# A change to a kernel

A Trainium2 kernel in raw Bass. Each change is traced through the code before it is run; then its result is given, and at the end why.

## The inputs

From the reference program:

~~~python
D_MODEL = 1024
BATCH = 1
SEQ = 256
DEPTH = 2
GRID_W = 64
CTX_LEN = 256
LN_EPS = 1e-5
D_CONV = 512
CONV_WIDTH = 31
N_Q_HEADS = 8
N_KV_HEADS = 2
HEAD_DIM = 64
WINDOW = 128
BLOCK = 128
ROPE_BASE = 10000.0
D_ATTN = N_Q_HEADS * HEAD_DIM
D_KV = N_KV_HEADS * HEAD_DIM
N_MLSTM_HEADS = 4
MLSTM_HEAD_DIM = 128
D_MLSTM = N_MLSTM_HEADS * MLSTM_HEAD_DIM
CHUNK = 64
N_GATE_COLS = 2 * 2 * N_MLSTM_HEADS
N_BRANCHES = 3
IN_SPLITS = (2 * D_CONV, D_ATTN, D_KV, D_KV, D_MLSTM, D_MLSTM, D_MLSTM, D_MLSTM, N_GATE_COLS, N_BRANCHES * D_MODEL)
D_IN = 2 * D_CONV + D_ATTN + 2 * D_KV + 4 * D_MLSTM + N_GATE_COLS + N_BRANCHES * D_MODEL
N_EXPERTS = 16
N_GROUPS = 4
EXPERTS_PER_GROUP = N_EXPERTS // N_GROUPS
TOP_K = 2
D_EXPERT = 512
kernel_name = "hybrid_conv_swa_mlstm_moe_dit"
_drawn_inputs = setup_inputs
def setup_inputs(seed: int = 0) -> dict:
    key = jax.random.key(seed)
    ks = iter(jax.random.split(key, 40))
    f32 = jnp.float32
    def nrm(shape, scale):
        return jax.random.normal(next(ks), shape, f32) * scale
    D = D_MODEL
    beta = (8.0 * DEPTH) ** -0.25
    f_bias = jnp.linspace(3.0, 6.0, N_MLSTM_HEADS, dtype=f32)
    ig_b = nrm((DEPTH, 2, N_MLSTM_HEADS), 0.1)
    fg_b = f_bias + nrm((DEPTH, 2, N_MLSTM_HEADS), 0.1)
    return {
        "x": nrm((BATCH, SEQ, D), 1.0),
        "c": nrm((BATCH, D), 1.0),
        "ctx": nrm((BATCH, CTX_LEN, D), 1.0),
        "c_ctx": nrm((D,), 1.0),
        "ln_in_g": 1.0 + nrm((D,), 0.02),
        "ln_in_b": nrm((D,), 0.02),
        "w_router": nrm((D, N_EXPERTS), D ** -0.5),
        "b_router": nrm((N_EXPERTS,), 0.01),
        "w_mod": nrm((DEPTH, D, 6 * D), D ** -0.5),
        "b_mod": nrm((DEPTH, 6 * D), 0.02),
        "w_in": nrm((DEPTH, D, D_IN), D ** -0.5),
        "conv_w": nrm((DEPTH, CONV_WIDTH, D_CONV), CONV_WIDTH ** -0.5),
        "conv_b": nrm((DEPTH, D_CONV), 0.02),
        "conv_ln_g": 1.0 + nrm((DEPTH, D_CONV), 0.02),
        "conv_ln_b": nrm((DEPTH, D_CONV), 0.02),
        "w_a_out": nrm((DEPTH, D_CONV, D), D_CONV ** -0.5),
        "attn_sink": nrm((DEPTH, N_Q_HEADS), 0.5),
        "w_b_out": nrm((DEPTH, D_ATTN, D), D_ATTN ** -0.5),
        "mlstm_gate_b": jnp.stack([ig_b, fg_b], axis=2),
        "mlstm_norm_g": 1.0 + nrm((DEPTH, D_MLSTM), 0.02),
        "w_c_out": nrm((DEPTH, D_MLSTM, D), D_MLSTM ** -0.5),
        "w_out": nrm((DEPTH, D, D), beta * D ** -0.5),
        "ln1_g": 1.0 + nrm((DEPTH, D), 0.02),
        "ln1_b": nrm((DEPTH, D), 0.02),
        "moe_w_gu": nrm((DEPTH, N_EXPERTS, D, 2 * D_EXPERT), D ** -0.5),
        "moe_w_dn": nrm((DEPTH, N_EXPERTS, D_EXPERT, D), beta * D_EXPERT ** -0.5),
        "ln2_g": 1.0 + nrm((DEPTH, D), 0.02),
        "ln2_b": nrm((DEPTH, D), 0.02),
    }
def setup_inputs(seed=0):
    import zlib
    import numpy as np
    out = dict(_drawn_inputs(seed))
    spreads = {}
    factors = {'conv_b': 6.042,
     'conv_ln_g': 7.382,
     'conv_ln_b': 8.0,
     'attn_sink': 22.82,
     'mlstm_norm_g': 7.351}
    for name, (base, spread) in spreads.items():
        noise = np.random.default_rng([zlib.crc32(name.encode()), seed]).standard_normal(out[name].shape)
        drawn = base * np.exp(spread * noise) if base else spread * noise
        out[name] = __import__('jax').numpy.asarray(drawn.astype(out[name].dtype))
    for name, factor in factors.items():
        out[name] = (out[name] * factor).astype(out[name].dtype)
    return out
~~~

## The kernel

This version passes the check below. Parts that the changes do not touch are left out, as marked.

~~~python
from contextlib import ExitStack
import numpy as np
import concourse.bass as bass
from concourse import mybir
F32 = mybir.dt.float32
ALU = mybir.AluOpType
ACT = mybir.ActivationFunctionType
AX_X = mybir.AxisListType.X
P = 128
D = 1024
KD = D // P
DEPTH = 2
S_LAT, S_CTX = 256, 256
T = S_LAT + S_CTX
# ... lines 15 to 22 left out
FT = DE // P
# ... lines 24 to 30 left out
BANKS = 8
ROTATED = 7
MOD_BANK = 7
CAP = P // 4
QUAD = P // CAP
NX = KD + FT
MAX_BLOCKS = 48
# ... lines 38 to 51 left out
def attention_steps(layer):
    return len(attention_pairs(layer)) + 3
def key_range(qt):
    return (0, T) if qt < S_LAT // P else (S_LAT, T)
MOD_GROUPS = [
# ... lines 57 to 64 stand in the diff
MOD_AT = 2 * max(len(group) for group in MOD_GROUPS) - 2
FIRST_K = (2, 3, 0, 1)
BRANCH_A = [[(kind, 2 * c + g) for g in range(2)] for c in range(CT // 2) for kind in ("val", "gate")]
OPENED = BRANCH_A[0] + BRANCH_A[1]
def mod_group(m, u):
    return next(g for g, group in enumerate(MOD_GROUPS) if (m, u) in group)
def halves_to(g):
    return sum(len(halves) for halves in MOD_HALVES[:g + 1])
def gate_groups(layer):
    return (2,) if layer == 0 else (3, 4)
# ... lines 75 to 81 stand in the diff
def mod_at(layer, *spot):
    return MOD_SPREAD.get(spot, []) if layer == 0 else []
BRANCHES = ("bga", "bgb", "bgc")
SPREAD_GATES = [[(b, j) for j in range(layer + 1) for b in BRANCHES] for layer in range(DEPTH)]
SPREAD_KEPT = [1, 2]
# ... lines 87 to 99 left out
def spread_copies(layer, kind, i):
    done = []
    for group in range(len(SPREAD_GATES[layer]) // SPREAD_KEPT[layer]):
        last = (SPREAD_KEPT[layer] * (group + 1) - 1, KD - 1)
# ... lines 104 to 133 left out
STAGES = [
    ["values0", "values1", "band", "norm_g"] + [f"yab{x}" for x in range(4)] + [f"uT{x}" for x in range(4)]
    + [f"arena{x}" for x in range(4)] + ["told0", "told1", "rows"],
    ["context0", "context1", "values0", "values1", "band", "norm_g"] + [f"yab{x}" for x in range(4)]
    + ["arena2", "arena3"] + [f"uT{x}" for x in range(4)] + ["arena0", "arena1", "told0", "told1"],
# ... lines 139 to 144 stand in the diff
    name, fills = stage_of(layer, n), 0
    for l in range(layer + 1):
        parts = N_STAGED if l < layer else n + 1
        fills += sum(stage_of(l, x) == name for x in range(parts))
# ... lines 149 to 186 left out
def psum_order():
    order = [("c",), ("prep",)]
    order += [("tr1", 0, h, k) for h in range(2) for k in FIRST_K] + [("modt", 0)]
    for l in range(DEPTH):
        nt = token_tiles(l)
        order += [("tr1", l, 0, k) for k in range(KD // 2) if l]
        for kind, j in OPENED if l == 0 else []:
            order += [("modt", 1)] if (kind, j) == ("gate", 1) else []
            order += [(kind, l, j)]
# ... lines 196 to 202 stand in the diff
        order += [("mqk", l, t) for t in range(8)]
        order += [("mv", l, c, h) for c in range(2) for h in range(TT // 2)]
# ... lines 205 to 250 left out
def route_constants():
# ... lines 252 to 257 left out
    rows = [np.stack([token + 1, 2 * token + c + 1, 0 * token], 2).reshape(P, 3 * TT) for c in range(2)]
# ... lines 259 to 291 left out
def build(nc, a, out):
    order, place = psum_order()
    with ExitStack() as ctx:
        def sb(name, shape):
            return ctx.enter_context(nc.sbuf_tensor(name, shape, F32))
# ... lines 297 to 299 left out
        arena = sb("arena", [P, KD, T])
        upad = sb("upad", [P, CT, 2, S_LAT + 2 * PAD])
# ... lines 302 to 307 left out
        yab = sb("yab", [P, 8, T])
# ... lines 309 to 313 left out
        before = sb("before", [P, P])
# ... lines 315 to 319 left out
        cT = sb("cT", [P, KD, MOD_AT + 32])
        select = sb("select", [P, 32])
# ... lines 322 to 374 left out
        norm_rows = arena[0:32 * DEPTH, 4, 0:P]
        flat = arena[:, :, :].rearrange("p a b -> p (a b)")
        sq = flat[:, 0:CT * T].rearrange("p (a b) -> p a b", a=CT)
        grow = arena
        gate_sums = arena[:, 6, :]
# ... lines 380 to 386 stand in the diff
        o = 2 * TT * CAP
# ... lines 388 to 390 left out
        told = routing[:, o:o + 2 * TT * 3 * MAX_BLOCKS].rearrange("p (c t s b) -> p c t s b", c=2, t=TT, s=3)
# ... lines 392 to 402 left out
        table = routing[:, o:o + 3 * MAX_BLOCKS]
# ... lines 404 to 426 left out
        values = mv_tok[:, :, :, :].rearrange("p a b c -> p (a b c)")
        staging = {f"{name}{x}": buf[:, 2 * x:2 * x + 2, :].rearrange("p a b -> p (a b)")
# ... lines 429 to 440 left out
        g_rows = [qkT[:, 4:6, :].rearrange("p a b -> p (a b)"),
                  upad[:, :, :, :].rearrange("p a b c -> p (a b c)")[:, 0:D]]
        tri_buf = upad[:, :, :, :].rearrange("p a b c -> p (a b c)")[:, 0:2 * TT * P]\
            .rearrange("p (u s t) -> p u s t", u=2, s=TT)
        r_cover = convT[0:1, 0:2, :].rearrange("p a b -> p (a b)")[:, 0:MAX_BLOCKS * NE].rearrange("p (b e) -> p b e", e=NE)
        mod_rows = upad[:, :, :, :].rearrange("p a b c -> p (a b c)")[:, 2 * TT * P:2 * TT * P + 512]
        upad_flat = upad[:, :, :, :].rearrange("p a b c -> p (a b c)")
        probs_buf = [[upad_flat[:, 0:T], upad_flat[:, T:2 * T]], [arena[:, 4, :], arena[:, 7, :]]]
        rden_buf = upad_flat[:, 3 * T:3 * T + 2 * P]
        pT_buf = [convT[:, :, :], arena[:, 0:4, :]]
        router_rows = upad[:, :, :, :].rearrange("p a b c -> p (a b c)")[:, 2 * TT * P:2 * TT * P + T]
        hacc = convT[:, :, :].rearrange("p t (h d) -> p t h d", h=NH)
        hsq = arena[:, 0:TT, :].rearrange("p t (h d) -> p t h d", h=NH)
# ... lines 454 to 462 left out
        psum = [ctx.enter_context(nc.psum_tensor(f"psum{b}", [P, 512], F32)) for b in range(BANKS)]
        def sem(name):
            return ctx.enter_context(nc.semaphore(name))
        ready = [sem(f"psum_ready{b}") for b in range(ROTATED)]
        drained = [sem(f"psum_drained{b}") for b in range(ROTATED)]
        mod_used, mod_kept = sem("modulation_half_used"), sem("modulation_rows_kept")
# ... lines 469 to 502 left out
        quads_drained = [sem(f"quad_transposes_drained{i}") for i in range(2)]
# ... lines 504 to 506 left out
        down_drained = sem("block_down_drained")
# ... lines 508 to 513 stand in the diff
        us_stored = [sem(f"token_rows_stored{t}") for t in range(TT)]
        route_row_loaded, routed = sem("routing_constants_loaded"), sem("slot_rows_ready")
        y_stored = [sem(f"block_output_stored{u}") for u in range(2)]
        picked, counted, told_ready = sem("choices_ready"), sem("slots_ready"), sem("slots_told")
        first_told = sem("first_quad_told")
        to_token_ready, block_added = sem("block_to_token_ready"), sem("block_added_to_tokens")
        gathered = [sem(f"outputs_gathered{t}") for t in range(TT)]
        dve_chain, act_chain, out_sent = sem("dve_chain"), sem("act_chain"), sem("out_sent")
        def bank(*key):
            return psum[place[key][0]]
        def wait_ready(eng, *key):
            eng.wait_ge(ready[place[key][0]], place[key][1] + 1)
        def wait_bank(pe, *key):
            if place[key][1] > 0:
                pe.wait_ge(drained[place[key][0]], place[key][1])
        def wait_drained(eng, *key):
            eng.wait_ge(drained[place[key][0]], place[key][1] + 1)
        def maxima_of(l, i):
            return qkT[:, i % 4, :] if i in SENT_UNITS else bank("bm", l, i)
        def wait_maxima(eng, l, i):
            if i in SENT_UNITS:
                fills = [x for x in SENT_UNITS if x % 4 == i % 4]
                eng.wait_ge(maxima_loaded[i % 4], 16 * (l * len(fills) + fills.index(i) + 1))
# ... lines 537 to 549 left out
        quad_base = [sum(n_quads[:l]) for l in range(DEPTH)]
# ... lines 551 to 565 left out
        wmod = [a["w_mod"][l].rearrange("(k p) n -> p k n", p=P) for l in range(DEPTH)]
# ... lines 567 to 573 left out
        def slot_wide(s):
            return ring[:, s, :].rearrange("p (k n) -> p k n", k=4)
# ... lines 576 to 631 left out
        index = {key: n for n, (key, _, _) in enumerate(stream)}
        def slot_of(*key):
            return index[key] % NS
        def wait_slot(eng, *key):
            n = index[key]
            layers_before = sum(index[("expert", l, 0)] < n for l in range(DEPTH))
            eng.wait_ge(loaded[n % NS], 32 * (n // NS + 1 - layers_before))
        block = ctx.enter_context(nc.Block())
        setup, small, first_small, reloaded, taps = [], [], [], [], []
# ... lines 641 to 678 left out
        def _(sp):
            def load(key):
# ... lines 681 to 683 left out
                if kind == "mod":
                    u, half = key[2:]
# ... lines 686 to 711 left out
                for dst, src in pairs:
                    sp.dma_start(dst, src).then_inc(loaded[s], 16)
            def load_when_free(key):
                n = index[key]
                if key == ("a", 1, 0):
                    for t in range(2):
                        sp.wait_ge(gathered[t], 16)
                if n >= NS:
                    sp.wait_ge(stream[n - NS][1], stream[n - NS][2])
# ... lines 721 to 725 left out
            def wait_stage_free(l, name):
                if name.startswith("values"):
                    wait_ready(sp, "hv", l, len(UNITS) - 1, token_tiles(l) // 2 - 1)
                elif name.startswith("context"):
                    wait_ready(sp, "tr1", l, 1, KD // 2 - 1)
                elif name == "band":
                    sp.wait_ge(s_ready, pairs_done[l] + len(attention_pairs(l)))
                elif name == "norm_g":
                    sp.wait_ge(hn_ready, l + 1)
                elif name.startswith("yab"):
                    wait_ready(sp, "yb", l, KD - 1)
                elif name.startswith("uT"):
                    wait_ready(sp, "nat", l, token_tiles(l) - 1, 1)
# ... lines 739 to 745 stand in the diff
                    sp.wait_ge(quads_ready[1], quad_base[l] + 1)
                    for t in range(token_tiles(l)):
                        sp.wait_ge(us_stored[t], 16 * (l + 1))
            def stage(l, n):
                e, x = 1 + n // NX, n % NX
                name, stages = stage_of(l, n), len(STAGES[l])
                if n < stages:
                    wait_stage_free(l, name)
# ... lines 754 to 759 stand in the diff
            def stage_first_parts(l):
                for n in range(STAGES_EARLY[l], STAGES_EARLY[l] + 4):
                    stage(l, n)
            def load_expert(l):
                parts = expert_parts(l)
                for x in range(NX):
                    n = index[("expert", l, x // 2)]
                    if x % 2 == 0:
                        sp.wait_ge(stream[n - NS][1], stream[n - NS][2])
                    sp.dma_start(ring[:, n % NS, (x % 2) * D:(x % 2 + 1) * D], parts[x][0]).then_inc(w_loaded[x], 16)
                for n in range(STAGES_EARLY[l] + 4, N_STAGED):
                    stage(l, n)
            for dst, src in first_small:
                sp.dma_start(dst, src).then_inc(c_rows_loaded, 16)
            keys = [key for key, _, _ in stream]
            at = 0
            while at < len(keys):
                key = keys[at]
                l = key[1]
# ... lines 779 to 784 stand in the diff
                    if key == ("yc", l, 1):
                        stage_early(l)
                    if key == ("out", l, 3):
                        stage_first_parts(l)
            for t in range(2):
                sp.wait_ge(h_ready, sum(NORM_TILES) - 1 + t)
                sp.dma_start(out[0, t * P:(t + 1) * P, :], H[:, t, :]).then_inc(out_sent, 16)
            sp.wait_ge(out_sent, 32)
            for u in range(2):
                sp.wait_ge(quad_loaded[u], 16 * quads_before(DEPTH, u))
            for x in range(NX):
                sp.wait_ge(w_loaded[x], 16 * NE * DEPTH)
        @block.gpsimd
        def _(pool):
            def load_norm_rows(w):
                pool.wait_ge(rows_used, w)
                for x, dst in zip("gb", ln_rows_of(w)):
                    pool.dma_start(dst, a[f"ln{2 - w % 2}_{x}"][(w - 1) // 2].partition_broadcast(P))\
                        .then_inc(ln_loaded, 16)
            def dispatch_and_collect(l):
# ... lines 805 to 812 left out
                def gather_quad(p):
                    if p >= 3:
                        pool.wait_ge(quads_ready[1], quad_base[l] + p - 1)
# ... lines 816 to 825 left out
                def block_to_token(b):
                    if b >= 2:
                        pool.wait_ge(block_added, QUAD * (b - 1))
# ... lines 829 to 839 left out
                for b in range(nb):
# ... lines 841 to 848 left out
                    if b % QUAD == 0 and b // QUAD + 2 < nquad:
                        gather_quad(b // QUAD + 2)
                    pool.wait_ge(down_drained, base + b + 1)
                    pool.indirect_dma_start(ys, bass.IndirectOffsetOnAxis(y_row[:, b:b + 1], 0), y_blk[:, b % 2, :], None,
# ... lines 853 to 865 stand in the diff
            wait_ready(pool, "gate", 0, 0)
# ... lines 867 to 904 left out
        def _(pe):
            def mm(dst, lhsT, rhs, start=True, stop=True):
                return nc.tensor.matmul(dst, lhsT, rhs, start=start, stop=stop)
            def done(ins, *key):
                ins.then_inc(ready_of(*key), 1)
# ... lines 910 to 921 left out
            def taps_to_columns():
                pe.wait_ge(taps_loaded, 16)
                wait_bank(pe, "taps")
# ... lines 925 to 927 left out
                        last = nc.tensor.transpose(bank("taps")[:, o:o + TAPS], cw_rows[:, l, j * P:(j + 1) * P],
                                                   ident[0:TAPS, 0:TAPS])
                done(last, "taps")
            def keep_busy(b, count):
                for x in range(4 * count):
                    mm(b[:, (x % 4) * P:(x % 4 + 1) * P], ident[:, :], ident[:, :])
            for l in range(DEPTH):
                nt = token_tiles(l)
                n = nt * P
                def modulation(x):
# ... lines 938 to 952 stand in the diff
                    for x in pair:
                        modulation(x)
                def spread_gates(kind, i):
                    for x, k in spread_pieces(l, kind, i):
                        b, j = SPREAD_GATES[l][x]
                        group, part = divmod(x, SPREAD_KEPT[l])
                        if k == 0:
                            wait_slot(pe, b, l, j // 2)
# ... lines 961 to 967 stand in the diff
                        last = mm(psum[MOD_BANK][:, part * n:part * n + n],
                                  slot8(slot_of(b, l, j // 2))[:, k, j % 2 * P:(j % 2 + 1) * P], uT[:, k, 0:n],
                                  k == 0, k == KD - 1)
                        if (k, part) == (KD - 1, SPREAD_KEPT[l] - 1):
                            last.then_inc(spread_ready, 1)
                def modulation_columns(g):
                    pe.wait_ge(mod_kept, g + 1)
                    wait_bank(pe, "modt", g)
                    c = 2 * len(MOD_GROUPS[g])
                    for j in range(4):
                        last = mm(bank("modt", g)[:, j * c:(j + 1) * c], mod_rows[:, j * P:(j + 1) * P], select[:, 0:c])
                    done(last, "modt", g)
                def transposes(which, h, ks=range(KD // 2)):
                    pe.wait_ge(h_ready, norm_tiles(2 * l + which) + 2 * h + 2)
                    for k in ks:
# ... lines 983 to 1031 left out
                for j in range(CT):
                    ks = range(KD // 2, KD) if l == 0 and j < 2 else range(KD)
                    for x, kind in enumerate(("val", "gate")):
                        c = j // 2 * 2 + x
                        wait_slot(pe, "a", l, c)
                        by_channel(slot8(slot_of("a", l, c)), j % 2 * P, n, kind, l, j, ks=ks)
                    if l and j == 0:
# ... lines 1039 to 1044 stand in the diff
                w = slot8(slot_of("v", l))
                wait_bank(pe, "v", l)
                for t in range(TT):
                    for k in range(KD):
                        last = mm(bank("v", l)[:, t * P:(t + 1) * P], uT[:, k, t * P:(t + 1) * P], w[:, k, 0:P],
# ... lines 1050 to 1173 left out
                def weighted_values(i):
# ... lines 1175 to 1179 left out
                    for half in range(nt // 2):
                        wait_bank(pe, "hv", l, i, half)
# ... lines 1182 to 1215 left out
                for j in range(KD):
                    cols = (j % 2) * P
                    if j % 2 == 0:
                        wait_slot(pe, "yab", l, j // 2)
# ... lines 1220 to 1232 left out
                def gate_rows(which, first):
                    for g in gate_groups(l):
                        wait_drained(pe, "modt", g)
# ... lines 1236 to 1256 left out
                for key in out_keys(l):
                    c, part = key[2:]
# ... lines 1259 to 1321 left out
                def first_quad():
                    pe.wait_ge(drained[X_BANK[0]], uses_until(("count", l))[X_BANK[0]])
                    if l:
                        pe.wait_ge(quads_drained[0], quad_base[l])
                    keep_busy(psum[X_BANK[0]], 2 if l == 0 else 5)
                    pe.wait_ge(first_told, l + 1)
# ... lines 1328 to 1335 stand in the diff
                            pe.wait_ge(quads_drained[i], quad_base[l])
                        for k in range(4):
                            for t in range(nt):
                                last = mm(psum[X_BANK[i]][:, k * P:(k + 1) * P],
                                          u_nat[:, t, (4 * i + k) * P:(4 * i + k + 1) * P], first_slots[:, t, :],
# ... lines 1341 to 1358 stand in the diff
                base, qbase = blk_base[l], quad_base[l]
                def quad_transposes(p, i):
                    u = p % 2
                    pe.wait_ge(quad_loaded[u], 16 * (quads_before(l, u) + (p + 1) // 2))
                    pe.wait_ge(quads_drained[i], qbase + p)
                    if l:
                        pe.wait_ge(quads_drained[1 - i], qbase + p + i)
                        pe.wait_ge(hidT_drained, base + QUAD * (p - 1) + 1 + i)
# ... lines 1367 to 1369 left out
                    last.then_inc(quads_ready[i], 1)
                def part(x):
# ... lines 1372 to 1379 stand in the diff
                            last = mm(up_bank(l, b)[q * CAP:(q + 1) * CAP, :],
                                      xT_blk[:, (b // QUAD) % 2, k, (b % QUAD) * CAP:(b % QUAD + 1) * CAP],
                                      w[:, :, q * P:(q + 1) * P], k == 0, k == KD - 1)
                        last.then_inc(w_used[k], 1)
                def hidden_transposes(b):
                    pe.wait_ge(up_drained, base + b + 1)
                    if l:
                        pe.wait_ge(hidT_drained, base + b)
                        for i in range(2):
                            pe.wait_ge(quads_drained[i], qbase + min((b + QUAD - 1 - i) // QUAD, nquad - 1) + 1)
# ... lines 1390 to 1393 left out
                def down(b, loads):
# ... lines 1395 to 1399 left out
                    for x in range(FT):
                        pe.wait_ge(w_loaded[KD + x], loads)
# ... lines 1402 to 1406 left out
                def add_to_tokens(b):
                    pe.wait_ge(down_drained, base + b + 1)
                    pe.wait_ge(to_token_ready, b + 1)
                    for t in range(nt):
                        for q in range(QUAD):
                            rows = slice(q * CAP, (q + 1) * CAP)
# ... lines 1413 to 1418 left out
                for b in range(nb + 1):
                    loads_before = loads
                    if b:
                        up(b - 1, (6, 7), loads_before)
# ... lines 1423 to 1436 stand in the diff
                        hidden_transposes(b - 1)
                    if b < nb:
                        up(b, (4, 5), loads)
                        if b % QUAD in (1, 2) and b // QUAD + 1 < nquad:
# ... lines 1441 to 1444 left out
                        down(b - 1, loads_before)
# ... lines 1446 to 1451 stand in the diff
        def _(act):
            chain = [0]
# ... lines 1454 to 1461 left out
            f(cT[:, :, MOD_AT:MOD_AT + 2], cT[:, :, MOD_AT:MOD_AT + 2], ACT.Silu).then_inc(c_ready, 1)
# ... lines 1463 to 1470 left out
            for l in range(DEPTH):
                nt = token_tiles(l)
                n = nt * P
                def keep_rows(g):
                    act.wait_ge(mod_used, halves_to(g))
                    if g:
                        wait_ready(act, "modt", g - 1)
                    f(mod_rows, psum[MOD_BANK][:, :], ACT.Copy).then_inc(mod_kept, 1)
                if l == 0:
                    norm_std(0, 1)
                    for h in range(2):
                        for k in FIRST_K[:2]:
                            wait_ready(act, "tr1", 0, h, k)
                            f(uT[:, 2 * k:2 * k + 2, h * 256:(h + 1) * 256],
                              bank("tr1", 0, h, k)[:, :].rearrange("p (c t) -> p c t", c=2), ACT.Copy)\
# ... lines 1486 to 1537 left out
                if l == 0:
                    keep_rows(1)
                    act.dma_start(taps[0][0], taps[0][1]).then_inc(taps_loaded, 16)
                    modulate_later_tiles()
                for j in range(CT):
# ... lines 1543 to 1545 left out
                    f(arena[:, 4 + j % 2, 0:n], bank("gate", l, j)[:, 0:n], ACT.Sigmoid).then_inc(drained_of("gate", l, j), 1)
# ... lines 1547 to 1550 left out
                f(gate_sums, bank("ig", l)[:, :], ACT.Copy).then_inc(drained_of("ig", l), 1)
                for t in (4, 0, 1, 2, 3):
                    w = T if t >= 4 else n
                    wait_ready(act, "qk", l, t)
                    f(qkT[:, t, 0:w], bank("qk", l, t)[:, 0:w], ACT.Copy).then_inc(drained_of("qk", l, t), 1)
# ... lines 1556 to 1564 left out
                def values(c):
# ... lines 1566 to 1590 left out
                f(yab[:, 0, 0:n], bank("var", l)[:, 0:n], ACT.Sqrt, bias=eps[:, :]).then_inc(drained_of("var", l), 1)
# ... lines 1592 to 1605 left out
                def keep_spread(group):
                    act.wait_ge(spread_ready, spread_before(l) + group + 1)
                    rows = spread_rows[l][group]
                    src = psum[MOD_BANK][:, :]
                    f(rows, src if l == 0 else src.rearrange("p (x t) -> p x t", x=2), ACT.Copy).then_inc(spread_kept, 1)
# ... lines 1611 to 1616 left out
                for i in range(len(pairs) + 4):
# ... lines 1618 to 1630 left out
                    if i % 2 and 0 <= i - 5 < len(pairs):
                        x = i // 2 - 2
                        wait_ready(act, "PV", l, x)
                        f(rden_buf, bank("PV", l, x)[:, 2 * P:4 * P], ACT.Copy).then_inc(rden_kept, 1)
# ... lines 1635 to 1659 left out
                for group, rows in enumerate(spread_rows[l]):
                    if l == 0:
                        f(gate_of(0, 0, group), rows, ACT.Sigmoid).then_inc(spread_gates_ready, 1)
                    else:
                        f(sig[:, 2 * group:2 * group + 2, 0:S_LAT], rows, ACT.Sigmoid).then_inc(spread_gates_ready, 1)
# ... lines 1665 to 1670 left out
                for j in range(spread, KD):
                    if j == spread + 1:
                        for h in range(NH):
                            wait_ready(act, "yc", l, h)
                            f(yc[:, h, 0:n], bank("yc", l, h)[:, 0:n], ACT.Copy).then_inc(drained_of("yc", l, h), 1)
# ... lines 1676 to 1700 left out
                base, qbase = blk_base[l], quad_base[l]
                def quad_copy(p, i):
                    act.wait_ge(quads_ready[i], qbase + p + 1)
                    if p >= 2:
                        act.wait_ge(up_ready, base + QUAD * (p - 1))
                    f(xT_blk[:, p % 2, 4 * i:4 * i + 4, :], quad_bank(l, p, i)[:, :].rearrange("p (k t) -> p k t", k=4), ACT.Copy)\
                        .then_inc(quads_drained[i], 1)
                def hidden_copy(b):
# ... lines 1709 to 1711 left out
                    f(hT_blk[:, b % 2, :], hidden_bank(l, b), ACT.Copy).then_inc(hidT_drained, 1)
                def silu(b):
# ... lines 1714 to 1717 left out
                    f(gated_blk[:, b % 2, :], up_bank(l, b)[:, P:2 * P], ACT.Copy).then_inc(silu_ready, 1)
                def output(b):
                    act.wait_ge(down_ready, base + b + 1)
                    u = b % 2
                    if l:
                        if b >= 2:
                            act.wait_ge(block_added, QUAD * (b - 1))
                        f(y_blk[:, u, :], down_bank(l, b), ACT.Copy).then_inc(down_drained, 1)
# ... lines 1726 to 1728 left out
                    f(y_blk[:, u, :], down_bank(l, b), ACT.Copy, scale=w_slot[:, b:b + 1]).then_inc(down_drained, 1)
# ... lines 1730 to 1739 left out
                    if b:
                        output(b - 1)
# ... lines 1742 to 1752 stand in the diff
        @block.vector
        def _(dve):
# ... lines 1755 to 1792 left out
            def gain_and_bias(w, t):
# ... lines 1794 to 1799 left out
                ins = v.scalar_tensor_tensor(H[:, t, :], b_row, ALPHA, H[:, t, :], ALU.mult, ALU.add)
# ... lines 1801 to 1805 left out
            def fold_norm(w, tiles=slice(0, KD)):
                l, which = divmod(w, 2)
                sh, sc = (SH1, SC1) if which == 0 else (SH2, SC2)
                scale = modT[:, l, sc + tiles.start:sc + tiles.stop, :]
                shift = modT[:, l, sh + tiles.start:sh + tiles.stop, :]
                g, b = (lnT[:, w, i, tiles].unsqueeze(2).broadcast_to([P, tiles.stop - tiles.start, 2]) for i in range(2))
                v.tensor_tensor(fold[:, w, 0, tiles, :], scale, g, ALU.mult)
                link(v.tensor_tensor(fold[:, w, 1, tiles, :], scale, b, ALU.mult))
                v.tensor_tensor(fold[:, w, 1, tiles, :], fold[:, w, 1, tiles, :], shift, ALU.add).then_inc(folded, 1)
# ... lines 1815 to 1826 left out
            for l in range(DEPTH):
# ... lines 1828 to 1830 left out
                def modulation(g):
                    wait_ready(dve, "modt", g)
                    group = MOD_GROUPS[g]
                    cols = bank("modt", g)[:, 0:8 * len(group)].rearrange("p (j s c) -> p j s c", j=4, c=2)
                    runs = [s for s in range(len(group)) if s == 0 or group[s][1] != group[s - 1][1] + 1]
                    for s0, s1 in zip(runs, runs[1:] + [len(group)]):
                        m, u = group[s0]
                        x = slice(4 * u, 4 * (u + s1 - s0))
                        last = v.tensor_tensor(modT[:, m, x, :].rearrange("p (s j) c -> p j s c", j=4), cols[:, :, s0:s1, :],
                                               smallT[:, m, x].rearrange("p (s j) -> p j s", j=4).unsqueeze(3)
                                               .broadcast_to([P, 4, s1 - s0, 2]), ALU.add)
                    last.then_inc(drained_of("modt", g), 1)
                if l == 0:
                    modulation(0)
                    wait_drained(dve, "modt", 0)
                    fold_norm(0, slice(0, KD // 2))
                def modulate_later_tiles():
                    modulation(1)
                    wait_drained(dve, "modt", 1)
# ... lines 1850 to 1886 left out
                if l == 0:
                    wait_ready(dve, "taps")
# ... lines 1889 to 1894 stand in the diff
                wait_drained(dve, "igs", l)
# ... lines 1896 to 1953 left out
                v.tensor_tensor(convT[:, :, 0:n], convT[:, :, 0:n],
                                yab[:, 0:1, 0:n].broadcast_to([P, CT, n]), ALU.mult).then_inc(scaled_ready, 1)
# ... lines 1956 to 2025 left out
                def outputs(i):
                    h, d = UNITS[i]
                    r = 32 * d + h
                    for half in range(nt // 2):
                        b = bank("hv", l, i, half)
                        wait_ready(dve, "hv", l, i, half)
# ... lines 2032 to 2037 left out
                        if d == 0:
                            v.tensor_tensor(dst, b[:, 0:2 * MH + 2].rearrange("p (t c) -> p t c", t=2)[:, :, 0:MH],
                                            den[:, 2, :].unsqueeze(2).broadcast_to([P, 2, MH]), ALU.mult)\
                                .then_inc(drained_of("hv", l, i, half), 1)
                        else:
# ... lines 2043 to 2045 left out
                            last.then_inc(drained_of("hv", l, i, half), 1)
                        wait_drained(dve, "hv", l, i, half)
# ... lines 2048 to 2063 left out
                if l == 0:
                    modulation(3)
# ... lines 2066 to 2072 stand in the diff
                link(v.tensor_reduce(hs[:, 0], hv, AX_X, ALU.add))
                link(v.tensor_scalar(hs[:, 0], hs[:, 0], 1.0 / MH, None, ALU.mult))
# ... lines 2075 to 2105 left out
                for key in out_keys(l):
                    c, part = key[2:]
# ... lines 2108 to 2210 left out
                step = MAX_BLOCKS + 1
# ... lines 2212 to 2230 left out
                v.tensor_copy(table, bank("table", l)[:, 0:3 * MAX_BLOCKS]).then_inc(drained_of("table", l), 1)
# ... lines 2232 to 2243 left out
                for e in range(1, NE):
                    before_e = dve.value_load(blocks_to[0:1, e - 1:e], min_val=1, max_val=n_blocks[l])
                    for x in range(NX):
                        part = (e - 1) * NX + x
# ... lines 2248 to 2304 left out
~~~

## The check

Each version is built for the chip and then run in the instruction-level simulator with its race detector on. The run must end, and the outputs must be finite and agree with the reference within bounds. A version can fail by a data race, a semaphore race, a deadlock, NaN or inf, wrong values, a read of memory that it has not written, or a refusal by the build. The simulator fills memory that was never written with NaN and refuses most reads of bytes that still belong to an earlier tile.

## Change 1, to the kernel above

~~~diff
--- before.py
+++ after.py
@@ -57,8 +57,9 @@
     [(0, 0), (0, 2)],
     [(0, 1), (0, 3)],
     [(0, u) for u in range(4, 12)],
-    [(1, u) for u in (0, 1, 2, 3, 6, 7, 8, 9, 11)],
+    [(1, u) for u in (0, 1, 2, 3, 6, 11)],
     [(1, u) for u in (4, 5, 10)],
+    [(1, u) for u in (7, 8, 9)],
 ]
 MOD_HALVES = [[(m, u, half) for m, u in group for half in range(2)] for group in MOD_GROUPS]
 MOD_ORDER = [x for halves in MOD_HALVES for x in halves]
@@ -75,7 +76,7 @@
 def in_pairs(halves):
     return [halves[i:i + 2] for i in range(0, len(halves), 2)]
 MOD_SPOTS = ([("mqk", t) for t in range(1, 8, 2)] + [("mv", c, 1) for c in range(2)] + [("mo", c, 1) for c in range(2)]
-             + [("step", i) for i in range(1, attention_steps(0))])
+             + [("step", i) for i in (1, 2, 3, 4, 5, 6, 7, 9, 11, 13, 15, 17)])
 MOD_SPREAD = dict(zip(MOD_SPOTS, in_pairs(MOD_HALVES[2]) + [[x] for x in MOD_HALVES[3]]))
 assert len(MOD_SPOTS) == len(MOD_SPREAD)
 COLUMNS_STEP, COLUMNS_UNIT = 5, len(UNITS)
@@ -139,6 +140,9 @@
 ]
 STAGES_EARLY = [STAGES[layer].index("yab0") for layer in range(DEPTH)]
 N_STAGED = (NE - 1) * NX
+BORDER = MOD_HALVES[5]
+BORDER_PARTS = [("uT1", "uT2"), ("uT3", "arena0"), ("arena1", "arena2"), ("arena3", "uT0"), ("values0", "values1"),
+                ("told0", "told1")]
 def stage_of(layer, n):
     return STAGES[layer][n % len(STAGES[layer])]
 def stage_fills(layer, n):
@@ -196,7 +200,7 @@
         for j in range(2 if l == 0 else 0, CT):
             order += [("val", l, j), ("gate", l, j)]
             order += [("tr1", l, 1, k) for k in range(KD // 2) if l and j == 0]
-        order += [("taps",)] if l == 0 else []
+        order += [("taps",)] if l == 0 else [("modt", 5)]
         order += [("v", l), ("ig", l), ("qk", l, 4), ("igs", l)]
         order += [("qk", l, t) for t in range(4)]
         order += [("perm", l, t) for t in range(5)]
@@ -380,7 +384,7 @@
         w_buf = arena
         merged = arena
         u_nat = flat.rearrange("p (a b) -> p a b", a=TT)
-        y_tok = [buf.rearrange("p a b -> p (a b)")[:, u * 2 * D:(u + 1) * 2 * D] for buf in (arena[:, :, :], yab[:, :, :])
+        y_tok = [buf.rearrange("p a b -> p (a b)")[:, u * 2 * D:(u + 1) * 2 * D] for buf in (yab[:, :, :], arena[:, :, :])
                  for u in range(2)]
         routing = mqk[:, :, :].rearrange("p a b -> p (a b)")
         in_place = routing[:, 0:2 * TT * CAP].rearrange("p (c t r) -> p c t r", c=2, t=TT)
@@ -508,6 +512,7 @@
         w_loaded = [sem(f"expert_part_loaded{x}") for x in range(NX)]
         w_staged = {name: sem(f"staged_in_{name}") for name in staging}
         constants_reloaded = sem("constants_reloaded")
+        border_loaded = [sem(f"border_modulation_half_loaded{x}") for x in range(len(BORDER))]
         w_used = [sem(f"expert_part_used{x}") for x in range(NX)]
         up_ready, down_ready = w_used[KD - 1], w_used[NX - 1]
         quad_loaded = [sem(f"quad_tokens_loaded{u}") for u in range(2)]
@@ -739,7 +744,7 @@
                 elif name.startswith("told"):
                     wait_ready(sp, "table", l)
                 elif name == "rows":
-                    wait_ready(sp, "modt", len(MOD_GROUPS) - 1)
+                    wait_ready(sp, "modt", 4)
                 elif l and name in ("arena2", "arena3"):
                     wait_ready(sp, *out_keys(l)[-1])
                 else:
@@ -754,6 +759,14 @@
                 else:
                     sp.wait_ge(w_loaded[(n - stages) % NX], 16 * (NE * l + 2 + (n - stages) // NX))
                 sp.dma_start(staging[name], expert_parts(l)[x][e]).then_inc(w_staged[name], 16)
+            def load_border(x):
+                m, u, half = BORDER[x]
+                for g, name in enumerate(BORDER_PARTS[x]):
+                    n = max(part for part in range(N_STAGED) if stage_of(0, part) == name)
+                    sp.wait_ge(w_loaded[n % NX], 16 * (2 + n // NX))
+                    sp.dma_start(staging[name].rearrange("p (k n) -> p k n", k=2),
+                                 wmod[m][:, 4 * half + 2 * g:4 * half + 2 * g + 2, u * 512:(u + 1) * 512])\
+                        .then_inc(border_loaded[x], 16)
             def stage_early(l):
                 for n in range(STAGES_EARLY[l]):
                     stage(l, n)
@@ -779,6 +792,8 @@
                 if key[0] == "expert":
                     load_expert(l)
                     at += NS
+                    for x in range(len(BORDER) if l == 0 else 0):
+                        load_border(x)
                 else:
                     load_when_free(key)
                     at += 1
@@ -853,13 +868,13 @@
                                             bounds_check=QUAD * TOP_K * T - 1, oob_is_err=False)\
                         .then_inc(y_stored[b % 2], 16)
                 pool.wait_ge(up_ready, blk_base[l] + nb)
+                for t in range(nt if l == 0 else 0):
+                    pool.wait_ge(gathered[t], 16)
+                load_norm_rows(2 * l + 2)
                 if l == 0:
                     pool.wait_ge(down_ready, blk_base[l] + nb)
                     for dst, src in reloaded:
                         pool.dma_start(dst, src).then_inc(constants_reloaded, 16)
-                for t in range(nt if l == 0 else 0):
-                    pool.wait_ge(gathered[t], 16)
-                load_norm_rows(2 * l + 2)
             for tile, (name, n) in enumerate((("x", S_LAT // P), ("ctx", S_CTX // P))):
                 pool.dma_start(H[:, 2 * tile:2 * tile + 2, :],
                                a[name].rearrange("b (t p) d -> p (b t) d", p=P)).then_inc(x_loaded[tile], 16)
@@ -938,15 +953,24 @@
                     m, u, half = x
                     g = mod_group(m, u)
                     s = MOD_GROUPS[g].index((m, u))
-                    wait_slot(pe, "mod", *x)
+                    if x in BORDER:
+                        pe.wait_ge(border_loaded[BORDER.index(x)], 32)
+                    else:
+                        wait_slot(pe, "mod", *x)
                     if g and (s, half) == (0, 0):
                         pe.wait_ge(mod_kept, g)
-                    if (g, s, half) == (len(MOD_GROUPS) - 1, 0, 0):
+                    if (g, s, half) == (4, 0, 0):
                         pe.wait_ge(spread_kept, spread_before(1))
-                    w = slot_wide(slot_of("mod", *x))
+                    if x == BORDER[0]:
+                        pe.wait_ge(quads_drained[1], quad_base[1])
                     for q in range(4):
+                        if x in BORDER:
+                            name = BORDER_PARTS[BORDER.index(x)][q // 2]
+                            w = staging[name][:, (q % 2) * 512:(q % 2 + 1) * 512]
+                        else:
+                            w = slot_wide(slot_of("mod", *x))[:, q, :]
                         last = mm(psum[MOD_BANK][32 * q:32 * q + 32, :],
-                                  cT[:, 4 * half + q, MOD_AT - 2 * s:MOD_AT - 2 * s + 32], w[:, q, :],
+                                  cT[:, 4 * half + q, MOD_AT - 2 * s:MOD_AT - 2 * s + 32], w,
                                   (s, half) == (0, 0), (s, half) == (len(MOD_GROUPS[g]) - 1, 1))
                     last.then_inc(mod_used, 1)
                 def modulation_pair(pair):
@@ -961,7 +985,7 @@
                         if (k, part) == (0, 0):
                             pe.wait_ge(spread_kept, spread_before(l) + group)
                             if group == 0 and l == 0:
-                                pe.wait_ge(mod_kept, len(MOD_GROUPS) - 1)
+                                pe.wait_ge(mod_kept, 4)
                             if group == 0 and l:
                                 pe.wait_ge(mod_kept, len(MOD_GROUPS))
                                 pe.wait_ge(quads_drained[1], quad_base[l])
@@ -1039,6 +1063,8 @@
                         transposes(0, 1)
                 if l == 0:
                     taps_to_columns()
+                else:
+                    modulation_columns(5)
                 if l:
                     inputs_ready(1)
                 wait_slot(pe, "v", l)
@@ -1328,8 +1354,7 @@
                     for t in range(nt):
                         for c in range(2):
                             wait_drained(pe, "nat", l, t, c)
-                    if l == 0:
-                        pe.wait_ge(mod_kept, len(MOD_GROUPS))
+                    pe.wait_ge(mod_kept, 5 if l == 0 else len(MOD_GROUPS))
                     pe.wait_ge(spread_kept, spread_before(l + 1))
                     for i in range(2):
                         if quad_base[l]:
@@ -1341,18 +1366,17 @@
                                           t == 0, t == nt - 1)
                         last.then_inc(quads_ready[i], 1)
                 first_quad()
-                def routing_table():
-                    pe.wait_ge(told_ready, l + 1)
-                    wait_bank(pe, "table", l)
-                    for c in range(2):
-                        for t in range(nt):
-                            for q in range(QUAD):
-                                last = mm(bank("table", l)[q * CAP:(q + 1) * CAP, 0:3 * MAX_BLOCKS], in_place[:, c, t, :],
-                                          told[:, c, t, :, :].rearrange("p s b -> p (s b)"), (c, t) == (0, 0),
-                                          (c, t) == (1, nt - 1))
-                    done(last, "table", l)
-                    if l == 0:
-                        modulation_columns(4)
+                pe.wait_ge(told_ready, l + 1)
+                wait_bank(pe, "table", l)
+                for c in range(2):
+                    for t in range(nt):
+                        for q in range(QUAD):
+                            last = mm(bank("table", l)[q * CAP:(q + 1) * CAP, 0:3 * MAX_BLOCKS], in_place[:, c, t, :],
+                                      told[:, c, t, :, :].rearrange("p s b -> p (s b)"), (c, t) == (0, 0),
+                                      (c, t) == (1, nt - 1))
+                done(last, "table", l)
+                if l == 0:
+                    modulation_columns(4)
                 final = uses_until(("modt", 4) if l == 0 else ("table", l))
                 pe.wait_ge(drained[G_BANK[0]], final[G_BANK[0]])
                 nb, nquad = n_blocks[l], n_quads[l]
@@ -1372,8 +1396,6 @@
                     return ring[:, index[("expert", l, x // 2)] % NS, (x % 2) * D:(x % 2 + 1) * D]
                 def up(b, pieces, loads):
                     for k in pieces:
-                        if b == 0 and k in (0, 4):
-                            pe.wait_ge(quads_drained[k // 4], qbase + 1)
                         pe.wait_ge(w_loaded[k], loads)
                         w = part(k).rearrange("p (g n) -> p g n", g=2)
                         for q in range(QUAD):
@@ -1423,14 +1445,13 @@
                     if b < nb:
                         e = pe.value_load(expert_id[0:1, b:b + 1], min_val=0, max_val=NE - 1)
                         loads = e * 16 + 16 * (NE * l + 1)
-                        if b and b % QUAD == 0:
+                        if b % QUAD == 0:
                             for i in range(2):
                                 pe.wait_ge(quads_drained[i], qbase + b // QUAD + 1)
                         if base + b >= 2:
                             pe.wait_ge(up_drained, base + b - 1)
                         up(b, (0, 1, 2, 3), loads)
                         if b == 0:
-                            routing_table()
                             for bk, use in final.items():
                                 pe.wait_ge(drained[bk], use)
                     if b:
@@ -1446,6 +1467,8 @@
                 pe.wait_ge(down_drained, base + nb)
                 if l == 0:
                     gate_rows(1, G2)
+                    for x in BORDER:
+                        modulation(x)
                 else:
                     add_to_tokens(nb - 1)
         @block.scalar
@@ -1742,11 +1765,17 @@
                 if l == 0:
                     for u in range(2):
                         act.wait_ge(y_stored[u], 16 * stores_before(l + 1, u))
-                    for t in range(nt):
+                    def gather_tile(t):
                         act.dma_start(y_tok[t], ys[TOP_K * QUAD * P * t:TOP_K * QUAD * P * (t + 1), :].rearrange("(p r) d -> p (r d)", p=P))\
                             .then_inc(gathered[t], 16)
+                    for t in range(2):
+                        gather_tile(t)
                     act.wait_ge(rows_used, 2 * l + 2)
                     gate_rows(1)
+                    act.wait_ge(mod_used, halves_to(5))
+                    for t in range(2, nt):
+                        gather_tile(t)
+                    keep_rows(5)
             for t in range(2):
                 act.wait_ge(ln_var, norm_steps(2 * DEPTH) + t + 1)
                 f(sd[:, t:t + 1], mv[:, t:t + 1, 1], ACT.Sqrt, bias=eps[:, :]).then_inc(ln_std, 1)
@@ -1889,6 +1918,10 @@
                     v.tensor_copy(cwT[:, :, :, :], bank("taps")[:, 0:8 * TAPS]
                                   .rearrange("p (l j w) -> p l j w", l=DEPTH, j=CT)).then_inc(drained_of("taps"), 1)
                     wait_drained(dve, "taps")
+                else:
+                    modulation(5)
+                    wait_drained(dve, "modt", 5)
+                    fold_norm(2 * DEPTH - 1)
                 wait_ready(dve, "igs", l)
                 v.tensor_scalar(grow[:, 7, :], bank("igs", l)[:, :], gate_bias[:, l:l + 1], None, ALU.add)\
                     .then_inc(drained_of("igs", l), 1)
@@ -2066,7 +2099,7 @@
                 if l == 0:
                     for g in (2, 3):
                         wait_drained(dve, "modt", g)
-                    for w in range(1, 2 * DEPTH):
+                    for w in (1, 2):
                         fold_norm(w)
                 hs = hstat[:, :, 0:NH * nt].rearrange("p a (t h) -> p a t h", t=nt)
                 hv = hacc[:, 0:nt]
~~~

### Trace

1. The hunks in order.
- MOD_GROUPS: old group 3 is split. Group 3 has 6 units, group 4 has 3, and a new group 5 has (1,7), (1,8), (1,9).
- MOD_SPOTS: twelve listed steps.
- BORDER and BORDER_PARTS: six halves, two staging buffers each.
- `psum_order`: `("modt", 5)` goes into layer 1 after val/gate.
- `y_tok`: yab comes first, then arena.
- `border_loaded`: six new semaphores.
- `rows` now waits on modt 4.
- `load_border` is added on SP after `load_expert(0)`.
- Pool: norm rows load before the constants reload.
- PE `modulation`: border operands come from staging.
- `mod_kept` counts are changed.
- `modulation_columns(5)` runs in layer 1.
- The routing table goes back before the block loop, and the quad waits are merged.
- BORDER matmuls run at the end of layer 0.
- ACT: the gathers are split, then `keep_rows(5)`.
- DVE: `modulation(5)` and `fold_norm(3)` in layer 1, and the layer 0 folds become w = 1, 2.

2. Counts. MOD_SPOTS has 4 + 2 + 2 + 12 = 20 entries. Group 2 gives 16 halves, so 8 pairs, and group 3 gives 12 singles, which is 20. The assert holds. MOD_AT becomes 2*8 - 2 = 14 and cT narrows to 46 columns. The largest s is 7, so its slice starts at 0 and ends at 32. `halves_to(5)` = 4+4+16+12+6+6 = 48. These agree.

3. Do the `mod_kept` thresholds follow? Group g starts on `mod_kept >= g`. Layer 0 spread gates need groups 0 to 3, hence 4. The layer 0 first quad needs group 4, hence 5. Layer 1 uses `len(MOD_GROUPS)` = 6. Group 5 opens bank 7 after `mod_kept >= 5` and after `pe.wait_ge(quads_drained[1], quad_base[1])`, so the quad copies out of that bank are over. These thresholds are right.

4. Can SP load border weights over a staged part still being copied? `n` is the last part staged in that name, and the wait is `w_loaded[n % NX]` at 16*(2 + n//NX). Part n is expert e = 1 + n//NX, and with the first fill its count is 16*(e+1), the same number. `border_loaded[x]` receives two DMAs of 16 and PE waits for 32, the full total. The Trainium skill says two DMAs in flight on one semaphore mislead only below the full count, and here the wait asks for all of it.

5. Can the gather into arena overwrite border weights before PE reads them? Tiles 2 and 3 now target arena, and ACT first does `act.wait_ge(mod_used, halves_to(5))`, i.e. 48, which the last border matmul supplies. uT is rewritten in layer 1 after tr1 matmuls that PE issues after those. Closed by the 48.

6. Is there a cycle? PE reaches BORDER after `gate_rows(1, G2)`, whose drains come from ACT's `gate_rows(1)`, placed before ACT's wait on 48. SP's wait on `w_loaded` depends on expert copies, not on later SP work. Pool waits for all four `gathered`, which come after 48, and only then loads norm rows. `reloaded` follows that. No printed line before 48 needs the reload. No cycle is visible.

7. Routing table and quads. With `b % QUAD == 0`, b = 0 waits both quads at qbase + 1, replacing the removed waits for k = 0 and 4. The table is issued after `first_quad()` and waits told_ready; `final` is waited after the first four up pieces. The order is sound.

8. Fold coverage. Layer 1 units 0..3 are in group 3, so `fold_norm(2)` in layer 0 is fed. Units 6 to 9 feed `fold_norm(3)`, which now follows `wait_drained(dve, "modt", 5)`. Gate units 4, 5, 10, 11 sit in groups 3 and 4, as `gate_groups(1)` says.

9. Lifetime of `mod_rows`. ACT writes it at the end of layer 0: `f(mod_rows, psum[MOD_BANK][:, :], ACT.Copy)`. PE reads it in `modulation_columns(5)`: `mm(..., mod_rows[:, j * P:(j + 1) * P], select[:, 0:c])`. That read comes in layer 1, after the whole loop `for j in range(CT)` of val and gate matmuls. The buffer is `upad` flattened, columns 2*TT*P to 2*TT*P + 512. TT = 4, so 1024 to 1536.

10. What else uses those columns by then? `upad` is `[P, CT, 2, S_LAT + 2 * PAD]`. With CONV_WIDTH 31, PAD is 15 and a row is 286, so each channel tile takes 572. Tile j = 2 starts at 1144; its first segment is 1144 to 1430, wholly inside `mod_rows`. The segment's data columns are 1159 to 1415. This is the padded conv input that branch A fills from val and sigmoid(gate).

11. When does DVE fill it? The product lines are left out, but the bank order bounds them. In layer 1 the order runs val2, gate2, val3, gate3, modt5, v, ig, qk4, igs over seven rotated banks, so qk4 reuses val2's bank. ACT's printed drain in that loop is of gate. DVE's next printed act after `modulation(5)` and `fold_norm` is `wait_ready(dve, "igs", l)`, and igs is issued after qk4. So val2 must be drained earlier, and if by DVE, before `modulation(5)` in its program: DVE would otherwise hold up qk4 and igs for ever. The product for j = 2 thus needs val2 and gate2 only.

12. Does anything order that product after PE's read of `mod_rows`? PE issues modt5 after gate3, two matmul groups past gate2. DVE would wait on val2's ready count and ACT's sigmoid, both satisfied earlier. `wait_bank(pe, "modt", 5)` looks seven uses back, to the last tr1, and `mod_kept >= 6` orders only ACT's write. No printed wait makes the j = 2 write follow the read, and one that did would be a new wait before the product, while the DVE hunk adds only the three lines afterwards.

13. How did earlier groups avoid this? Group 1 is turned to columns before gate 1, and `modulate_later_tiles` waits for it. Groups 2 to 4 are turned after the layer 0 conv and before layer 1, so `upad` was idle. Group 5 is the first to cross into a live `upad`. Clearing of layer 1's pad columns, if done early, would strike the same bytes.

14. Weighing. Groups, bank 7, border staging and gathers close on printed waits. `mod_rows` does not: DVE's conv input for channel tile 2 and PE's column matmul touch columns 1159 to 1415 with no order between them. If DVE goes first, the modulation columns would also be wrong, but the race detector should speak earlier. The one reserve is that the product's lines are not printed. The forecast is a data race in layer 1.

Verdict before the run: it fails with a data race (chance of passing: 14 in 100).

### Result

The version failed with a data race.

~~~text
RaceCondition: Single-core race (core 0)
READ(upad) without proper synchronization with prior op WRITE(upad) which is DVE instruction #868, but this READ is only synchronized with DVE instructions through #866.
Prior Instruction I-15888 : DVE TensorTensor wait:S[psum_drained0]>=34 out=[dt.float32@upad_set+1159:[[2288, 128], [1, 256]]] in=[dt.float32@psum6_set:[[512, 128], [1, 256]], dt.float32@arena_set+2048:[[4096, 128], [1, 256]]] op=AluOpType.mult  update:S[psum_drained6]++1
Current Instruction I-7970 :  PE Matmult out=[dt.float32@psum3_set+6:[[512, 128], [1, 6]]] in=[dt.float32@select_set:[[32, 128], [1, 6]], dt.float32@upad_set+1152:[[2288, 128], [1, 128]]] start_tensor_calc=True stop_tensor_calc=True tile_size=(128, 128) tile_position=(0, 0) 
~~~

## Trying a fix

Step 12 found it. DVE #868, I-15888, writes `upad` from column 1159, tile 2's first segment of step 10; PE's I-7970 reads 1152 to 1280 of `mod_rows`, synchronized only through #866. Tile 1's second segment, 858 to 1144, overlaps too, so the read must precede both products.

~~~diff
--- before.py
+++ after.py
@@ -194,4 +194,5 @@
     for l in range(DEPTH):
         nt = token_tiles(l)
+        order += [("modt", 5)] if l else []
         order += [("tr1", l, 0, k) for k in range(KD // 2) if l]
         for kind, j in OPENED if l == 0 else []:
@@ -201,5 +202,5 @@
             order += [("val", l, j), ("gate", l, j)]
             order += [("tr1", l, 1, k) for k in range(KD // 2) if l and j == 0]
-        order += [("taps",)] if l == 0 else [("modt", 5)]
+        order += [("taps",)] if l == 0 else []
         order += [("v", l), ("ig", l), ("qk", l, 4), ("igs", l)]
         order += [("qk", l, t) for t in range(4)]
@@ -1064,6 +1065,4 @@
                 if l == 0:
                     taps_to_columns()
-                else:
-                    modulation_columns(5)
                 if l:
                     inputs_ready(1)
@@ -1470,4 +1469,5 @@
                     for x in BORDER:
                         modulation(x)
+                    modulation_columns(5)
                 else:
                     add_to_tokens(nb - 1)
@@ -1874,4 +1874,8 @@
                     wait_drained(dve, "modt", 0)
                     fold_norm(0, slice(0, KD // 2))
+                else:
+                    modulation(5)
+                    wait_drained(dve, "modt", 5)
+                    fold_norm(2 * DEPTH - 1)
                 def modulate_later_tiles():
                     modulation(1)
@@ -1919,8 +1923,4 @@
                                   .rearrange("p (l j w) -> p l j w", l=DEPTH, j=CT)).then_inc(drained_of("taps"), 1)
                     wait_drained(dve, "taps")
-                else:
-                    modulation(5)
-                    wait_drained(dve, "modt", 5)
-                    fold_norm(2 * DEPTH - 1)
                 wait_ready(dve, "igs", l)
                 v.tensor_scalar(grow[:, 7, :], bank("igs", l)[:, :], gate_bias[:, l:l + 1], None, ALU.add)\
~~~

PE reads `mod_rows` before layer 1, and DVE waits for that read at its layer 1 start, ahead of the products. The wait on `mod_kept` also puts ACT's `gate_rows(1)` first. Group 5 drains before its bank returns, and the bank sequence from `v` on is unchanged. The risks are a left-out clearing of the pads before DVE's new wait, and a fixed block-phase bank that the shifted order now meets. Chance of passing: 73 in 100.

The patched version passed the check.

The run passed, so moving the column read and DVE's wait out of layer 1's convolution cures the fault; it was not run on a chip. It gives up the overlap of group 5's columns with branch A. That DVE's wait precedes any clearing of the pads was a guess at left-out lines, and no hunk was tested alone. The try was wrong to say that tile 1's product also had to follow the read. In layer 1 `n` is 256, since `psum[MOD_BANK][:, part * n:part * n + n]` puts two parts in one bank of 512 columns, and the reported product writes 256 columns, into the first segment alone. Tile 1's first segment is 572 to 858, below `mod_rows`.

## Why change 1 failed

Engines are ordered only by semaphores: the Trainium skill's page "Trainium Architecture — The Big Picture" states it. A buffer that two engines share therefore needs a wait from the last reader to the next writer. A chip could be harmed too: `fold_norm(3)` could take wrong modulation.

Before the change the last group was turned to columns in layer 0, ahead of layer 1's writes into `upad`. The change put group 5's read after layer 1's gate 3, with no wait between it and the product for channel tile 2, which writes the same columns.

The trace in hindsight. The forecast was right. Steps 9 to 12 decided it, and the message confirms the product that steps 11 and 12 inferred from left-out lines. They looked at channel tile 2, the tile whose first segment lies in `mod_rows`; the second segments are not filled by layer 1's 256 tokens.

Step 13 is false in "so `upad` was idle": `probs_buf` uses columns 0 to 1024, `rden_buf` 1536 to 1792, and `router_rows` the very columns 1024 to 1536. The first two avoid `mod_rows` by column, not by idleness. Step 6 is false in saying that all four gathers come after 48: ACT issues tiles 0 and 1 before its wait on 48, and only tiles 2 and 3 after it, though Pool's wait for all four still ends after 48.

The pad-clearing remark in step 13 was a guess, and the runs do not show where the clearing stands. The border loads, gathers and semaphore counts of steps 3 to 6 also stand in the patched version.

To carry over. When a change delays the read of a kept value past a phase boundary, list every alias of its buffer, work out the column ranges, and look for a wait that orders each later writer in the new phase after that read.
